# A change to a kernel

A Trainium2 kernel in raw Bass. Each change is traced through the code before it is run; then its result is given, and at the end why.

## The inputs

From the reference program:

~~~python
D_MODEL = 1024
BATCH = 1
SEQ = 512
DEPTH = 1
GLA_HEADS = 4
GLA_DK = 128
GLA_DV = 128
GLA_RANK = 16
GLA_TAU = 16.0
GLA_CHUNK = 64
CONV_CH = D_MODEL // 2
CONV_K = 3
SWA_Q_HEADS = 8
SWA_KV_HEADS = 2
SWA_HEAD_DIM = 64
SWA_WINDOW = 128
D_FF = 2816
FFN_CONV_K = 3
N_BRANCH = 3
EPS = 1e-6
MIX_SIZES = (
    GLA_HEADS * GLA_DK,
    GLA_HEADS * GLA_DK,
    GLA_HEADS * GLA_DV,
    GLA_HEADS * GLA_DV,
    GLA_RANK,
    CONV_CH,
    CONV_CH,
    CONV_CH,
    SWA_Q_HEADS * SWA_HEAD_DIM,
    SWA_KV_HEADS * SWA_HEAD_DIM,
    SWA_KV_HEADS * SWA_HEAD_DIM,
    N_BRANCH * D_MODEL,
)
D_IN_TOTAL = sum(MIX_SIZES)
N_META = 16
D_MIX = 2 * D_MODEL
HG_WIDTH = D_MIX // 2
HG_DK = 128
HG_HEADS = HG_WIDTH // 128
HG_DV = HG_WIDTH // HG_HEADS
HG_KEY = HG_HEADS * HG_DK
HG_CHUNK = 16
M2_WIDTH = D_MIX - HG_WIDTH
M2_HEADDIM = 64
M2_HEADS = M2_WIDTH // M2_HEADDIM
M2_STATE = 128
M2_GROUPS = 2
M2_HPG = M2_HEADS // M2_GROUPS
M2_GN = M2_GROUPS * M2_STATE
M2_CONV = 4
def setup_inputs(seed=0):
    out = dict(first_inputs(seed))
    for name, value in second_inputs(seed + 1).items():
        if name != "x":
            out[name + "_2"] = value
    return out
def setup_inputs(seed=0):
    import zlib
    import numpy as np
    out = dict(_drawn_inputs(seed))
    spreads = {}
    factors = {'gla_b_alpha': 8.0,
     'gla_norm_g': 7.108,
     'swa_sinks': 8.0,
     'g_ffn': 3.373,
     'hg_lb_logits_2': 8.0,
     'hg_norm_w_2': 3.248,
     'm2_conv_b_2': 3.42,
     'm2_d_2': 2.761,
     'ffn_conv_b_2': 4.798}
    for name, (base, spread) in spreads.items():
        noise = np.random.default_rng([zlib.crc32(name.encode()), seed]).standard_normal(out[name].shape)
        drawn = base * np.exp(spread * noise) if base else spread * noise
        out[name] = jnp.asarray(drawn.astype(out[name].dtype))
    for name, factor in factors.items():
        out[name] = (out[name] * factor).astype(out[name].dtype)
    return out
~~~

## The kernel

This version passes the check below. Parts that the changes do not touch are left out, as marked.

~~~python
from contextlib import ExitStack
import numpy as np
import concourse.bass as bass
from concourse import mybir
ALU = mybir.AluOpType
ACT = mybir.ActivationFunctionType
AXX = mybir.AxisListType.X
F32 = mybir.dt.float32
F32R = mybir.dt.float32r
I32 = mybir.dt.int32
P = 128
D = 1024
KD = D // P
SEQ = 512
META = 16
T2 = META + SEQ
BLK = 128
NBLK = SEQ // BLK
BANK = 512
EPS = 1e-6
GLA_H, GLA_C, GLA_RANK, GLA_TAU = 4, 64, 16, 16.0
SWA_G, SWA_T, SWA_HD, SWA_W = 2, 4, 64, 128
CONV_T = 4
FF = 2816
FT = FF // P
# ... lines 26 to 30 left out
USED = META - 2
UNIT = 128
PER = 8
RAW = 3
GA = KD * GLA_RANK
SPL = 3
AHEAD = SPL - 1
MERGE = [(m, br) for m in range(KD) for br in range(2)] + [(m, 2) for m in range(KD)]
# ... lines 39 to 59 left out
def plan():
    groups = []
    def full(kind, n, matrix, col, op="u", k=KD, k0=0, i0=0):
        groups.append((kind, n, [(matrix, k0 + i, col, op, i) for i in range(i0, i0 + k)]))
    o, at = {}, 0
# ... lines 65 to 86 left out
    hq, hf, hi, hg, mz, mx, mb, mc, dt = 0, 1024, 2048, 3072, 4096, 5120, 6144, 6400, 6656
# ... lines 88 to 95 left out
    for kind, t in SSM_ORDER:
# ... lines 97 to 107 left out
GROUPS, FIRST2 = plan()
NG = len(GROUPS)
FIRST_UNIT = [0]
# ... lines 111 to 114 left out
GROUP_OF = {(k, i): n for n, (k, i, _) in enumerate(GROUPS)}
ENDS = sorted({FIRST_UNIT[g + 1] - 1 for g in range(NG)}
              | {min(PER * (s + 1), len(UNITS)) - 1 for s in range(SLABS)})
END_NO = {u: n + 1 for n, u in enumerate(ENDS)}
# ... lines 119 to 123 left out
def slot_of(g):
    return g % SLOTS1 if g < FIRST2 else SLOTS1 + (g - FIRST2 + 1) % SLOTS2
# ... lines 126 to 133 left out
    kind = GROUPS[g][0]
    if g < FIRST2 or kind == "down2":
        return META, T2
    return (USED, T2) if kind in ("oh", "om", "up2", "hg", "mz") else (0, T2)
def base_of(g):
    n = columns(g)[1] - columns(g)[0]
    if g < FIRST2:
        return slot_of(g) * BANK
    first = 2 * BANK * (slot_of(g) - SLOTS1)
    return first if n <= BANK else first + BANK - halves(n)[0][1]
LINE = 64
def halves(n):
    half = 2 * -(-n // 4)
# ... lines 147 to 161 left out
def schedule():
    after = {g: [] for g in range(NG)}
# ... lines 164 to 189 left out
    last = GLA_H + HG_H - 1
# ... lines 191 to 193 left out
        after[g].sort(key=lambda s: s[0] == "prep")
# ... lines 195 to 199 left out
    for kind, which in (("wo", "g_ffn"), ("down", "norm1"), ("om", "norm2"), ("down2", "final")):
        at = [(1, k) if kind == "om" else k for k in range(KD)]
# ... lines 202 to 212 left out
    for where in [("mb", 0), ("mc", 0)] + SSM_ORDER:
# ... lines 214 to 232 left out
        at = after[GROUP_OF[where]]
        if where[0] == "om":
            at[0:0] = pieces
        else:
            early = [x for x in pieces if x[0] == "silu"]
            at[0:0] = early
            at.extend(x for x in pieces if x not in early)
    after[GROUP_OF[("mz", 0)]].append(("square_low", last))
    steps = [("ga_parts", 0)] + [("raw", ("g_mix", k)) for k in range(KD)] + [("slab", 0)]
    steps += [("square", ("g_mix", k)) for k in range(4)] + [("slab", 1)]
    steps += [("square", ("g_mix", k)) for k in range(4, KD)] + [("ga", 0)]
    for g in range(NG):
        if GROUPS[g][:2] == ("gv", 0):
            steps.append(("norm", "g_mix"))
        steps.append(("group", g))
# ... lines 248 to 257 stand in the diff
for _kind, _i in STEPS:
    _new = []
    if _kind == "head_d" and _i < GLA_H:
        _new = [("y", _i)]
    if _kind == "head_v":
        _new = [("v", _i - GLA_H)]
    if _kind == "ssm_v2":
        _new = [("v2", _i)]
    if _kind == "group":
        _k, _j, _ = GROUPS[_i]
        _new = {"cb": [("y", GLA_H + (_j if _k == "cb" else 0))], "y": [("m", _j[0])] if _k == "y" and _j[1] == 2 else [],
                "up": [("a", _j[0])] if _k == "up" and _j[1] else [],
                "up2": [("a2", _j[0])] if _k == "up2" and _j[1] else []}.get(_k, [])
    for _t in _new:
        TILE_NO[_t] = len(TILE_NO) + 1
# ... lines 273 to 278 left out
def program(nc, weights, w_ga, xT, metaT, params, consts, cmask, w_alpha, outT):
    with ExitStack() as ctx:
        def sb(name, shape, dt=F32, scope=ctx):
            return scope.enter_context(nc.sbuf_tensor(name, shape, dt))
        def sem(name):
            return ctx.enter_context(nc.semaphore(name))
        ps = ctx.enter_context(nc.psum_tensor("ps", [P, 8, BANK], F32))
        pf = ps[:].rearrange("p b n -> p (b n)")
        h_res = sb("h_res", [P, KD, T2])
# ... lines 288 to 290 left out
        w_hi = sb("w_hi", [P, SPL, PER * UNIT], F32R)
        w_lo = sb("w_lo", [P, SPL, PER * UNIT], F32R)
        par = sb("par", [P, NPAR])
        cst = sb("cst", [P, CW])
        ones = sb("ones", [P, P])
# ... lines 296 to 299 left out
        r_bc = sb("r_bc", [P, T2])
        gain1 = sb("gain1", [P, KD])
        full = sb("full", [P, 2, T2])
# ... lines 303 to 308 left out
        def pc(name, i=0, rows=P):
            return par[0:rows, PCOL[name] + i:PCOL[name] + i + 1]
        def carve(arena):
            at = [0]
# ... lines 313 to 335 left out
        a_hi = sb("a_hi", [P, FT, SEQ], F32R, s2)
        a_lo = sb("a_lo", [P, FT, SEQ], F32R, s2)
        ffn = sb("ffn", [P, 7, SEQ], F32, s2)
# ... lines 339 to 345 left out
        take, at = carve(arena1[:, :])
# ... lines 347 to 365 left out
        take, at = carve(arena2[:, :])
# ... lines 367 to 387 left out
        dt_t, ac_t, sp = (take(T2, at_=i * T2) for i in (3, 4, 9))
# ... lines 389 to 416 left out
        m_sq = take(2, T2, at_=o2)
        o2 += 2 * T2
        m_st = take(NBLK, P, at_=11 * T2)
        assert max(o2, hg_end) <= N3, (o2, hg_end, N3)
        par_in, cst_in, meta_in, alpha_in = sem("par_in"), sem("cst_in"), sem("meta_in"), sem("alpha_in")
        ga_in, ga_hi_ok, ga_lo_ok, ga_end, ga_ok = (sem("ga_" + x) for x in ("in", "hi", "lo", "end", "ok"))
        gain_in, x_in = sem("gain_in"), [sem(f"x_in{i}") for i in range(KD)]
        w_in = [sem(f"w_in{i}") for i in range(RAW)]
        w_hi_ok, w_lo_ok, unit_end = sem("w_hi_ok"), sem("w_lo_ok"), sem("unit_end")
        acc_free = [sem(f"acc_free{i}") for i in range(SLOTS1 + SLOTS2)]
        dve_chain, act_chain, zeroed = sem("dve_chain"), sem("act_chain"), sem("zeroed")
# ... lines 428 to 433 stand in the diff
        gate2_ok = sem("gate2_ok")
        gain1_ok, gate_ok, up_ok = sem("gain1_ok"), sem("gate_ok"), sem("up_ok")
        out_ok, out_done = sem("out_ok"), sem("out_done")
        tile_lo = sem("tile_lo")
        act_part, silu_ok, f_ok = sem("act_part"), sem("silu_ok"), sem("f_ok")
        negb_ok, lbd_ok, lbe_ok, lb_ok = sem("negb_ok"), sem("lbd_ok"), sem("lbe_ok"), sem("lb_ok")
        pa_ok, sp_ok, cum_ok, exp_ok, ready = (sem(x) for x in ("pa_ok", "sp_ok", "cum_ok", "exp_ok", "ready"))
        sq_hi_ok, sq_lo_ok = sem("head_square_hi"), sem("head_square_lo")
        sc_turned, sc_ok = sem("scores_turned"), sem("scores_ok")
        st_a, st_b, st_c, st_d = sem("st_a"), sem("st_b"), sem("st_c"), sem("st_d")
        attn_ok, tok_ok, state_ok, o_ok, r_ok = (sem(x) for x in ("attn_ok", "tok_ok", "state_ok", "o_ok", "r_ok"))
        sw_s, sw_m, sw_e, sw_p, sw_t, sw_pt, sw_o = (sem(f"swa_{x}") for x in
                                                     ("scores", "max", "exp", "prob", "turned", "probT", "out"))
        sv_t, sv_ok, sw_hi, sw_lo = sem("sv_turned"), sem("sv_ok"), sem("swa_hi"), sem("swa_lo")
        ssm_sem = {x: sem("ssm_" + x) for x in
# ... lines 449 to 451 left out
        def acc(g, rows=P):
            c0, c1 = columns(g)
            return pf[0:rows, base_of(g):base_of(g) + c1 - c0]
        def product_done(eng, g):
            eng.wait_ge(unit_end, group_end(g))
        def evacuated(eng, g):
            eng.wait_ge(acc_free[slot_of(g)], TURN[g] + 1)
        def sums(which):
            c0, c1 = norm_columns(which)
            first = 7 * BANK if c1 - c0 <= BANK else 7 * BANK - halves(c1 - c0)[0][1]
            return first, c1 - c0
        def residual_ready(eng, which, k):
            if which == "g_mix":
                eng.wait_ge(x_in[k], 16)
            elif which == "norm2":
                evacuated(eng, GROUP_OF[("om", (1, k))])
            else:
                evacuated(eng, GROUP_OF[({"g_ffn": "wo", "norm1": "down", "final": "down2"}[which], k)])
        def square_parts(n):
            if n < GLA_H:
                return g_osq, y_hi[:, n, :], y_lo[:, n, :]
            return h_osq[:, USED:], v_hi[:, n - GLA_H, :], v_lo[:, n - GLA_H, :]
        def main(v):
# ... lines 475 to 480 stand in the diff
            sp.dma_start(par[:, 0:KD], params[:, 0:KD]).then_inc(gain_in, 16)
            sp.dma_start(w_raw[:, RAW - 1, 0:GA], w_ga).then_inc(ga_in, 16)
            for k in range(KD):
                sp.dma_start(h_res[:, k, META:T2], x_v[:, k, :]).then_inc(x_in[k], 16)
            for s in range(SLABS):
                if s >= RAW:
                    sp.wait_ge(w_lo_ok, s - RAW + 1)
                if s == RAW - 1:
                    sp.wait_ge(ga_lo_ok, 1)
                n = min(PER, len(UNITS) - PER * s) * UNIT
                sp.dma_start(w_raw[:, s % RAW, 0:n], weights[s, :, 0:n]).then_inc(w_in[s % RAW], 16)
                if s == 0:
                    sp.dma_start(par[:, KD:], params[:, KD:]).then_inc(par_in, 16)
                if s == 2:
                    sp.dma_start(cst[:, :], consts[:, 0:CW]).then_inc(cst_in, 16)
                    sp.dma_start(seg64, consts[:, CW:CW + SEQ]).then_inc(cst_in, 16)
# ... lines 497 to 511 stand in the diff
                if t % 4 == 0:
                    return
                pool.wait_ge(ssm_sem["sq"], t + 1)
                if t % 4 > 1:
                    pool.wait_ge(ssm_sem["added"], 3 * (t // 4) + t % 4 - 1)
# ... lines 517 to 526 stand in the diff
            last_tiles()
        @block.tensor
        def _(pe):
            def mm(out, lhsT, rhs, start=True, stop=True):
                return nc.tensor.matmul(out, lhsT, rhs, start=start, stop=stop)
            def turn(out, x):
                k = x.shape[0]
                return nc.tensor.transpose(out, x, ident[0:k, 0:k])
            def group(g):
                kind, idx, units = GROUPS[g]
                c0, c1 = columns(g)
                if TURN[g]:
                    evacuated(pe, [k for k in range(g) if slot_of(k) == slot_of(g)][-1])
# ... lines 540 to 546 left out
                for n, (_, _, _, op, i) in enumerate(units):
# ... lines 548 to 551 left out
                    if n == 0 or u % PER == 0:
                        pe.wait_ge(w_lo_ok, s + 1)
                    if op == "u":
                        which = "g_mix" if g < GROUP_OF[("up", (0, 0))] else "g_ffn" if g < FIRST2 else (
                            "norm2" if kind == "up2" else "norm1")
                        hi, lo = u_hi[:, i, u_columns(which, c0, c1)], u_lo[:, i, u_columns(which, c0, c1)]
                        pe.wait_ge(u_lo_ok, KD * NORMS.index(which) + i + 1)
                    elif op[0] == "y":
                        hi, lo = y_hi[:, 4 * int(op[1]) + i, :], y_lo[:, 4 * int(op[1]) + i, :]
                        if op == "y2":
                            pe.wait_ge(sw_lo, SWA_G * NBLK)
                        else:
                            pe.wait_ge(tile_lo, TILE_NO[("y", 4 * int(op[1]) + i)])
                    elif op == "m":
                        hi, lo = m_hi[:, i, :], m_lo[:, i, :]
                        pe.wait_ge(tile_lo, TILE_NO[("m", i)])
                    elif op == "a":
                        hi, lo = a_hi[:, i, :], a_lo[:, i, :]
                        pe.wait_ge(tile_lo, TILE_NO[("a" if kind == "down" else "a2", i)])
                    else:
                        hi, lo = v_hi[:, i, c0 - USED:c1 - USED], v_lo[:, i, c0 - USED:c1 - USED]
                        pe.wait_ge(tile_lo, TILE_NO[("v" if kind == "oh" else "v2", i)])
                    wh, wl = w_hi[:, s % SPL, w:w + rows], w_lo[:, s % SPL, w:w + rows]
# ... lines 575 to 579 left out
                    if u in END_NO:
                        last.then_inc(unit_end, 1)
            def ga(_):
                pe.wait_ge(ga_lo_ok, 1)
                wh, wl = w_hi[:, SPL - 1, :], w_lo[:, SPL - 1, :]
                for k in range(KD):
                    at = u_columns("g_mix", META, T2)
                    hi, lo = u_hi[:, k, at], u_lo[:, k, at]
                    cols = slice(GLA_RANK * k, GLA_RANK * (k + 1))
                    pe.wait_ge(u_lo_ok, k + 1)
                    for j, (wt, x) in enumerate(((wh, hi), (wl, hi), (wh, lo))):
                        last = mm(ps[0:GLA_RANK, 6, :], wt[:, cols], x, start=(k == 0 and j == 0),
                                  stop=(k == KD - 1 and j == 2))
# ... lines 593 to 605 stand in the diff
                if which == "norm1":
                    pe.wait_ge(meta_sum, 1)
                    mm(ps[:, 5, 0:META], ones[:, :], ffn[:, 4, 0:META])
                    mm(ps[:, 6, :], ones[:, :], r_bc[:, 0:SEQ])
                    pe.wait_ge(scaled_sum, 1)
                    mm(ps[:, 7, :], ones[:, :], ffn[:, 0, :]).then_inc(sum_ok, 1)
                    return
                for a, b in halves(n):
                    last = mm(pf[:, first + a:first + b], ones[:, :], r_bc[:, a:b])
                last.then_inc(sum_ok, 1)
            def prep(n):
                if n < GLA_H:
# ... lines 618 to 622 left out
                    mm(ps[:, 7, :], wal[0:GLA_RANK, n * P:(n + 1) * P], ga_sb[0:GLA_RANK, :]).then_inc(pa_ok, 1)
            def head_a(n):
# ... lines 625 to 633 left out
                for b in range(NBLK):
                    at = b * BLK
# ... lines 636 to 682 left out
            def head_d(n):
                gla = n < GLA_H
                pe.wait_ge(sq_lo_ok, n + 1)
                _, hi, lo = square_parts(n)
# ... lines 687 to 699 left out
            def swa_a(n):
# ... lines 701 to 708 left out
                for i in range(2):
                    for g in range(SWA_G):
                        lo = slice(SWA_HD * g, SWA_HD * (g + 1))
# ... lines 712 to 725 left out
            def swa_c(n):
# ... lines 727 to 730 left out
                for i in range(2):
                    js = range(1 if b == 0 else 0, 2)
                    at = (2 * th + i) * BLK
                    for j in js:
                        for g in range(SWA_G):
                            lo = slice(SWA_HD * g, SWA_HD * (g + 1))
# ... lines 737 to 749 left out
            def ssm_bc(g):
# ... lines 751 to 761 left out
                mm(ps[0:META, 7, 128:144], m_bc[g][:, 0:META], m_bc[2 + g][:, 0:META]).then_inc(S["bct"], 1)
# ... lines 763 to 791 left out
            def ssm_c(t):
# ... lines 793 to 795 left out
                for b in range(NBLK):
                    out = [ps[rows, 4, b * P:(b + 1) * P] for rows in side]
                    for i, rows in enumerate(side):
                        mm(out[i], m_xt[:, 0, b, rows], m_at[:, i, b, :], stop=False)
                    for i, rows in enumerate(side):
                        mm(out[i], m_st[:, b, rows], m_er[:, i, META + b * BLK:META + (b + 1) * BLK], start=False)
                for i, rows in enumerate(side):
                    last = mm(ps[rows, 7, 288:304], m_xtm[0:META, 0, rows], m_atm[0:META, i, :])
                last.then_inc(S["C"], 1)
            def ssm_sum(g):
                pe.wait_ge(S["added"], 3 * (g + 1))
                pe.wait_ge(S["attn"], 5 if g == 0 else M2_T)
                pe.wait_ge(S["state"], 5 if g == 0 else M2_T)
                mm(ps[:, 5, :], ones[:, :], m_sq[:, g, META:T2])
# ... lines 810 to 822 stand in the diff
            chain = [0]
            table = [None]
            def f(out, in_, func, **k):
                if func in (ACT.Tanh, ACT.Sigmoid, ACT.Silu):
                    table[0] = func
                return nc.scalar.activation(out, in_, func, **k)
            def exp_ln():
                if table[0] != "exp_ln":
                    nc.scalar.preload_act_table_set("natural_log_exp_and_others")
                    table[0] = "exp_ln"
            def link(ins):
                chain[0] += 1
                ins.then_inc(act_chain, 1)
                act.wait_ge(act_chain, chain[0])
            split = [0]
            def split_weights(g):
                split_until(min(SLABS, (FIRST_UNIT[g + 1] - 1) // PER + AHEAD + 1))
            def split_until(until):
                for s in range(split[0], until):
# ... lines 842 to 845 left out
                    if s >= SPL:
                        act.wait_ge(unit_end, slab_end(s - SPL))
                    f(w_hi[:, s % SPL, 0:n], w_raw[:, s % RAW, 0:n], ACT.Copy).then_inc(w_hi_ok, 1)
                split[0] = max(split[0], until)
            def group(g):
                split_weights(g)
                kind, i, _ = GROUPS[g]
                if kind in ("gr", "hg"):
                    if kind == "gr" and i:
                        act.wait_ge(tile_lo, TILE_NO[("y", GLA_H + i - 1)])
# ... lines 856 to 859 left out
                    f(c_a if kind == "gr" else h_thg[:, USED:], gate, ACT.Tanh, scale=0.5).then_inc(act_part, 1)
                elif kind == "hf":
                    evacuated(act, g)
                    f(f2[i % 2], f2[i % 2], ACT.Tanh, scale=0.5).then_inc(act_part, 1)
                elif kind == "hq":
# ... lines 865 to 867 left out
                    f(h_thq, q2[i % 2], ACT.Tanh, scale=0.5).then_inc(act_part, 1)
                elif kind == "gate" and i[1] != 1:
                    gate_tanh(g)
                elif kind in ("up", "up2"):
                    j, half = i
                    c = FT * half + j
                    a = "a" if kind == "up" else "a2"
                    if half:
                        act.wait_ge(up_ok, j + 1 + (0 if kind == "up" else FT))
                        f(ffn[:, 4 + j % 2, :], ffn[:, (j % 2) * 2, :], ACT.Silu).then_inc(silu_ok, 1)
                    dst = ffn[:, (j % 2) * 2 + half, :]
                    if j >= 2:
                        act.wait_ge(tile_lo, TILE_NO[(a, j - 2)])
                    evacuated(act, g)
                    x = full[:, g % 2, 0:columns(g)[1] - columns(g)[0]]
                    if kind == "up":
                        f(dst, x, ACT.Identity, scale=pc("fconv", 3 * c + 2)).then_inc(act_part, 1)
                    else:
                        f(dst, x[:, META - USED:], ACT.Identity, scale=pc("fconv2", 3 * c + 2),
                          bias=pc("fconvb2", c)).then_inc(act_part, 1)
                elif kind == "dt":
# ... lines 889 to 895 left out
                    f(sp[0:M2_R, :], sp[0:M2_R, :], ACT.Ln, bias=ones[0:M2_R, 0:1]).then_inc(ssm_sem["dt"], 1)
                elif kind == "mz":
# ... lines 898 to 900 left out
                    f(full[:, i % 2, USED:], m_z[i % 2][:, USED:], ACT.Tanh, scale=0.5).then_inc(act_part, 1)
# ... lines 902 to 904 left out
            def gate_tanh(g):
                gate = mrg[:, KD + MERGE.index(GROUPS[g][1]) % 2, :]
                evacuated(act, g)
                f(gate, gate, ACT.Tanh, scale=0.5).then_inc(gate_ok, 1)
# ... lines 909 to 914 left out
            def ga_parts(_):
                exp_ln()
                act.wait_ge(ga_in, 16)
                f(w_hi[:, SPL - 1, 0:GA], w_raw[:, RAW - 1, 0:GA], ACT.Copy).then_inc(ga_hi_ok, 1)
            def raw(which_k):
# ... lines 920 to 922 left out
                if (which, k) == ("norm1", 0):
                    act.wait_ge(gain1_ok, 1)
                residual_ready(act, which, k)
                c0, c1 = norm_columns(which)
                f(u_hi[:, k, u_columns(which, c0, c1)], h_res[:, k, c0:c1], ACT.Identity, scale=gain_of(which, k)).then_inc(u_hi_ok, 1)
            def raw_meta(_):
                act.wait_ge(meta_in, 16)
                for k in range(KD):
                    last = f(u_hi[:, k, 0:META], h_res[:, k, 0:META], ACT.Identity, scale=pc("norm1", k))
                last.then_inc(meta_hi_ok, 1)
            def root(out, x, n):
                link(f(out, x, ACT.Ln, scale=1.0 / n, bias=pc("eps")))
# ... lines 935 to 940 stand in the diff
                n = c1 - c0
                out = full[:, k % 2, 0:n] if k else r_bc[:, 0:n]
                if which == "norm2" and k:
                    act.wait_ge(tile_lo, TILE_NO[("v2", M2_T - 1)])
                    out = m_y[:, k, 0:n]
# ... lines 946 to 952 stand in the diff
                        act.wait_ge(sq2_added, k - 2)
                    f(ffn[:, 1 + k % 2 if k else 0, :], h_res[:, k, c0:c1], ACT.Square, scale=pc("g_final", k))\
                        .then_inc(sq2_ok, 1)
                    if k == 0:
                        act.wait_ge(meta_in, 16)
# ... lines 958 to 969 stand in the diff
                act.wait_ge(sum_ok, i + 1)
                if which == "norm1":
                    f(r_bc[:, 0:META], ps[:, 5, 0:META], ACT.Ln, scale=1.0 / D, bias=pc("eps"))
# ... lines 973 to 984 stand in the diff
            def prep(n):
                if n >= GLA_H:
                    split_weights(GROUP_OF[("hg", n - GLA_H)] + 1)
                else:
                    exp_ln()
                    act.wait_ge(pa_ok, n + 1)
                    if n == 0:
                        act.wait_ge(negb_ok, 1)
                    x = ps[:, 7, :]
                    link(f(gt1, x, ACT.Abs, bias=pc("b_alpha", n)))
                    link(f(gt1, gt1, ACT.Exp, scale=-1.0))
                    f(gt1, gt1, ACT.Ln, bias=ones[:, 0:1])
                    f(gt2, x, ACT.Relu, scale=-1.0, bias=negb[:, n:n + 1]).then_inc(sp_ok, 1)
# ... lines 998 to 1003 left out
                    f(gcum, gcum, ACT.Exp, scale=-s).then_inc(exp_ok, 1)
            def prep_ln(n):
                exp_ln()
                act.wait_ge(f_ok, n - GLA_H + 1)
                f(lf2, f2[n % 2], ACT.Ln).then_inc(sp_ok, 1)
            def prep_exp(n):
# ... lines 1010 to 1014 left out
                f(h_mid, h_mid, ACT.Exp).then_inc(exp_ok, 1)
# ... lines 1016 to 1029 left out
            def head_c(n):
                gla = n < GLA_H
                act.wait_ge(st_c, n + 1)
                if n:
                    act.wait_ge(tile_lo, TILE_NO[("y", n - 1) if n <= GLA_H else ("v", n - 1 - GLA_H)])
# ... lines 1035 to 1044 left out
                x, hi, _ = square_parts(n)
                f(hi, x, ACT.Copy).then_inc(sq_hi_ok, 1)
# ... lines 1047 to 1059 left out
            def swa_a(n):
# ... lines 1061 to 1069 left out
                f(s_small[:, 4, :], s_small[:, 2, :], ACT.Exp).then_inc(sw_e, 1)
# ... lines 1071 to 1083 left out
            def ssm_bc(g):
                act.wait_ge(S["bct"], g + 1)
                if g == 0:
                    act.wait_ge(tile_lo, TILE_NO[("v", HG_H - 1)])
# ... lines 1088 to 1090 left out
            def ssm_a(t):
                act.wait_ge(S["A"], t + 1)
                for i in range(2):
# ... lines 1094 to 1097 left out
                    last = f(m_atm[0:META, i, :], ps[0:META, 7, 16 * i:16 * i + 16], ACT.Relu, scale=-1.0,
                             bias=m_colm[0:META, 0, 2 * t + i:2 * t + i + 1])
# ... lines 1100 to 1104 left out
                f(m_dtm[0:META, :], m_dtm[0:META, :], ACT.Exp).then_inc(S["exp"], 1)
                for i in range(2):
                    h = 2 * t + i
                    for b in range(NBLK):
                        last = f(m_at[:, i, b, :], ps[:, 4 + i, b * BLK:(b + 1) * BLK], ACT.Relu, scale=-1.0,
                                 bias=m_cols[:, 0, b, h:h + 1])
                link(last)
                f(m_atm[0:META], m_atm[0:META], ACT.Exp, scale=-1.0)
                f(m_at, m_at, ACT.Exp, scale=-1.0).then_inc(S["decay"], 1)
            def ssm_sq(t):
                act.wait_ge(S["gated"], t + 1)
                out = m_z[t % 2] if t % 4 else m_sq[:, t // 4, :]
                f(out[:, USED:], m_y[:, t, USED:], ACT.Square).then_inc(S["sq"], 1)
                if t == M2_T - 1:
                    exp_ln()
            def ssm_v2(t):
                product_done(act, GROUP_OF[("oh", KD - 1)])
                act.wait_ge(S["gated"], t + 1)
                f(v_hi[:, t, :], m_y[:, t, USED:], ACT.Identity, scale=pc("m2norm", t)).then_inc(S["v2hi"], 1)
            def ssm_sum(g):
                exp_ln()
                act.wait_ge(S["sum"], g + 1)
# ... lines 1127 to 1129 left out
                f(r[:, USED:], r[:, USED:], ACT.Exp, scale=-0.5).then_inc(S["r"], 1)
            stages = {"ga_parts": ga_parts, "raw": raw, "raw_meta": raw_meta, "slab": lambda s: split_until(s + 1), "square": square, "norm": norm, "bounds": bounds, "group": group_and_slab, "prep": prep, "prep_ln": prep_ln, "prep_exp": prep_exp, "slab_behind": slab_behind, "gate_tanh": gate_tanh, "head_a": head_a, "head_b": head_b, "head_c": head_c,
# ... lines 1132 to 1139 left out
        def _(dve):
# ... lines 1141 to 1143 left out
            def link(ins):
                chain[0] += 1
                ins.then_inc(dve_chain, 1)
                dve.wait_ge(dve_chain, chain[0])
            def tt(out, a, b, op):
                return V.tensor_tensor(out, a, b, op)
# ... lines 1150 to 1155 left out
            def scaled(out, x, s, r):
                return V.scalar_tensor_tensor(out=out, in0=x, scalar=s, in1=r, op0=ALU.mult, op1=ALU.mult)
            def twice_silu(out, th, x):
                return V.scalar_tensor_tensor(out=out, in0=th, scalar=1.0, in1=x, op0=ALU.add, op1=ALU.mult)
            def parts(hi, lo, x):
                link(V.tensor_copy(hi, x))
                tt(lo, x, hi, ALU.subtract).then_inc(tile_lo, 1)
            low = [0]
            def low_weights(g):
                low_until(min(SLABS, (FIRST_UNIT[g + 1] - 1) // PER + AHEAD + 1))
            def low_until(until):
                for s in range(low[0], until):
                    n = min(PER, len(UNITS) - PER * s) * UNIT
                    dve.wait_ge(w_hi_ok, s + 1)
                    tt(w_lo[:, s % SPL, 0:n], w_raw[:, s % RAW, 0:n], w_hi[:, s % SPL, 0:n], ALU.subtract)\
                        .then_inc(w_lo_ok, 1)
                low[0] = max(low[0], until)
            def ga_parts(_):
                link(V.memset(ones[:, :], 1.0))
                V.tensor_copy(ones_r[:, :], ones[:, 0:1]).then_inc(zeroed, 1)
# ... lines 1176 to 1179 left out
            def finish_up():
# ... lines 1181 to 1188 left out
                if kind == "up":
                    link(madd(dst[:, 1:], x[:, 0:SEQ - 1], pc("fconv", 3 * c + 1), dst[:, 1:]))
                    last = madd(dst[:, 2:], x[:, 0:SEQ - 2], pc("fconv", 3 * c), dst[:, 2:])
                else:
                    o = META - USED
                    link(madd(dst, x[:, o - 1:o - 1 + SEQ], pc("fconv2", 3 * c + 1), dst))
                    last = madd(dst, x[:, o - 2:o - 2 + SEQ], pc("fconv2", 3 * c), dst)
                if not half:
                    last.then_inc(up_ok, 1)
                    return
                link(last)
                dve.wait_ge(silu_ok, j + 1 + (0 if kind == "up" else FT + M2_T + 2 * M2_G))
                link(mul(ffn[:, 6, :], ffn[:, 4 + j % 2, :], dst))
# ... lines 1202 to 1207 stand in the diff
                    low_weights(g)
                free = acc_free[slot_of(g)]
                x = acc(g)
                n = columns(g)[1] - columns(g)[0]
                r = r_bc[:, USED:T2] if kind in ("hg", "mz") else r_bc[:, 0:n]
                product_done(dve, g)
                if g in ROOT_AT:
                    dve.wait_ge(rstd_ok, NORMS.index(ROOT_AT[g]) + 1)
                if g == 0:
                    mul(ga_sb[0:GLA_RANK, :], ps[0:GLA_RANK, 6, :], r[0:GLA_RANK, :]).then_inc(ga_ok, 1)
                if kind == "gq":
                    if i:
                        dve.wait_ge(st_a, i)
                    scaled(qf1, x, float(P) ** -0.5, r).then_inc(free, 1)
                elif kind == "gk":
                    mul(kf1, x, r).then_inc(free, 1)
                elif kind in ("gv", "hi"):
                    if i:
                        dve.wait_ge(st_a, i if kind == "gv" else GLA_H + i)
                    mul(vf1 if kind == "gv" else vf2, x, r).then_inc(free, 1)
# ... lines 1228 to 1239 left out
                elif kind == "sq":
                    scaled(s_q[:, i, :], x, float(SWA_HD) ** -0.5, r).then_inc(free, 1)
# ... lines 1242 to 1246 left out
                elif kind == "gate":
                    mul(mrg[:, KD + MERGE.index(i) % 2, :], x, r).then_inc(free, 1)
# ... lines 1249 to 1261 left out
                elif kind == "y":
                    m, br = i
                    dve.wait_ge(gate_ok, MERGE.index(i) + 1)
                    gate, part, more = mrg[:, KD + MERGE.index(i) % 2, :], mrg[:, m, :], mrg[:, KD + 2, :]
                    twice_silu(more if br else part, gate, x).then_inc(free, 1)
# ... lines 1267 to 1278 left out
                elif kind in ("down", "oh", "down2"):
                    c0, c1 = columns(g)
                    tile = h_res[:, i, c0:c1]
                    tt(tile, x, tile, ALU.add).then_inc(free, 1)
                elif kind in ("up", "up2"):
                    mul(full[:, g % 2, 0:n], x, r).then_inc(free, 1)
                    pending[0] = g
                elif kind == "dt":
                    rows = slice(0, M2_R)
                    mul(sp[rows, :], x[rows, :], r[rows, :]).then_inc(free, 1)
# ... lines 1289 to 1302 left out
            def om_add(i):
# ... lines 1304 to 1309 left out
                tt(tile, tile, om_r[:, c0:c1], ALU.add).then_inc(acc_free[slot_of(g)], 1)
            def hf_fin(i):
                dve.wait_ge(act_part, PART_NO[GROUP_OF[("hf", i)]])
                link(V.tensor_scalar(f2[i % 2], f2[i % 2], lb1[:, i:i + 1], lb[:, i:i + 1], ALU.mult, ALU.add))
                V.tensor_scalar(k2, f2[i % 2], -1.0, 1.0, ALU.mult, ALU.add).then_inc(f_ok, 1)
            def conv_tile(kind, i):
                return {"mb": m_bc[i % 2], "mc": m_bc[2 + i % 2], "mx": m_x[:, i % 2, :]}[kind]
            def conv1(which):
# ... lines 1318 to 1321 left out
                madd(dst[:, 3:], x[:, 0:T2 - 3], pc("m2conv", 4 * c), dst[:, 3:]).then_inc(S["conv"], 1)
# ... lines 1323 to 1325 left out
            def raw(which_k):
# ... lines 1327 to 1332 left out
                at = u_columns(which, c0, c1)
                V.scalar_tensor_tensor(out=u_lo[:, k, at], in0=h_res[:, k, c0:c1], scalar=gain_of(which, k),
                                       in1=u_hi[:, k, at], op0=ALU.mult, op1=ALU.subtract).then_inc(u_lo_ok, 1)
# ... lines 1336 to 1342 left out
            def square(which_k):
# ... lines 1344 to 1347 left out
                if k and which != "norm2" and (which, k) != ("final", KD - 1):
                    dve.wait_ge(sq_ok, KD * i + k + 1)
                    tt(r_bc[:, 0:n], r_bc[:, 0:n], full[:, k % 2, 0:n], ALU.add).then_inc(sq_added, 1)
                if which == "norm1" and k:
                    dve.wait_ge(sq2_ok, k + 1)
                    tt(ffn[:, 0, :], ffn[:, 0, :], ffn[:, 1 + k % 2, :], ALU.add).then_inc(sq2_added, 1)
                if which == "norm1" and k == 0:
                    dve.wait_ge(meta_sq, 1)
                    V.tensor_reduce(ffn[:, 4, 0:META], ffn[:, 3, 0:KD * META].rearrange("p (k t) -> p t k", t=META),
                                    AXX, ALU.add).then_inc(meta_sum, 1)
                if which == "norm1" and k == KD - 1:
                    dve.wait_ge(sq_added, (KD - 1) * (i + 1))
                    dve.wait_ge(sq2_added, KD - 1)
                    madd(ffn[:, 0, :], r_bc[:, 0:n], EPS, ffn[:, 0, :]).then_inc(scaled_sum, 1)
            def add_squares(which):
                i = NORMS.index(which)
                c0, c1 = norm_columns(which)
                total = r_bc[:, 0:c1 - c0]
                for k in range(1, KD):
                    dve.wait_ge(sq_ok, KD * i + k + 1)
                    tt(total, total, m_y[:, k, 0:c1 - c0], ALU.add).then_inc(sq_added, 1)
# ... lines 1369 to 1378 stand in the diff
                    taps = slice(PCOL["m2conv"], PCOL["m2convb"] + 12)
                    V.tensor_scalar(par[:, taps], par[:, taps], 0.5, None, ALU.mult)
                    mul(gain1[:, :], par[:, PCOL["g_final"]:PCOL["g_final"] + KD],
                        par[:, PCOL["norm1"]:PCOL["norm1"] + KD]).then_inc(gain1_ok, 1)
                    V.tensor_scalar(negb, par[:, PCOL["b_alpha"]:PCOL["b_alpha"] + GLA_H], -1.0, None, ALU.mult)\
                        .then_inc(negb_ok, 1)
            def bounds(_):
                a, b = PCOL["lb0"], PCOL["lb1"]
                tt(lb, par[:, b:b + HG_H], par[:, a:a + HG_H], ALU.subtract).then_inc(lbd_ok, 1)
                dve.wait_ge(lbe_ok, 1)
                link(V.tensor_scalar(lb, lb, 1.0, None, ALU.add))
                link(V.reciprocal(lb, lb))
                link(V.tensor_scalar(lb1, lb, -0.5, 0.5, ALU.mult, ALU.add))
                tt(lb, lb, lb1, ALU.add).then_inc(lb_ok, 1)
# ... lines 1393 to 1405 left out
            def prep(n):
                if n < GLA_H:
                    dve.wait_ge(act_part, PART_NO[GROUP_OF[("gr", n)]])
# ... lines 1409 to 1419 left out
                    tt(e[2], cum, bc(cum[:, :, GLA_C - 1], GLA_C), ALU.subtract).then_inc(cum_ok, 1)
# ... lines 1421 to 1439 left out
                dve.wait_ge(act_part, PART_NO[GROUP_OF[("hq", i)]])
# ... lines 1441 to 1470 left out
                dve.wait_ge(act_part, PART_NO[GROUP_OF[("hg", i)]])
                gate = h_gate[:, i % 2, USED:]
                twice_silu(gate, h_thg[:, USED:], gate).then_inc(gate2_ok, 1)
            def prep_sum(n):
# ... lines 1475 to 1478 left out
                tt(whole[:, :, 0:HG_S], whole[:, :, 0:HG_S], bc(h_mid, HG_S), ALU.subtract).then_inc(cum_ok, 1)
# ... lines 1480 to 1488 left out
            def head_b(n):
# ... lines 1490 to 1496 left out
                first = 1 if gla else 0
# ... lines 1498 to 1505 left out
            def square_low(n):
                dve.wait_ge(sq_hi_ok, n + 1)
                x, hi, lo = square_parts(n)
                tt(lo, x, hi, ALU.subtract).then_inc(sq_lo_ok, 1)
            def head_v(n):
# ... lines 1511 to 1515 left out
                hi, lo = (y_hi[:, i, :], y_lo[:, i, :]) if gla else (v_hi[:, i, :], v_lo[:, i, :])
# ... lines 1517 to 1520 left out
            def swa_a(n):
# ... lines 1522 to 1534 left out
                tt(pairs(s_small[:, 2, :]), sink, pairs(s_small[:, 0, :]), ALU.subtract).then_inc(sw_m, 1)
# ... lines 1536 to 1539 left out
            def swa_c(n):
# ... lines 1541 to 1544 left out
                hi = y_hi[:, to, b * BLK:(b + 1) * BLK]
                link(V.tensor_copy(hi, x))
                tt(y_lo[:, to, b * BLK:(b + 1) * BLK], x, hi, ALU.subtract).then_inc(sw_lo, 1)
            def ssm_dt(_):
# ... lines 1549 to 1551 left out
                V.scalar_tensor_tensor(out=ac_st[0:M2_R, :], in0=ac_hi[0:M2_R, :], scalar=minus_low, in1=ac_t[0:M2_R, :],
                                       op0=ALU.mult, op1=ALU.add).then_inc(S["stack"], 1)
# ... lines 1554 to 1618 left out
            stages = {"ga_parts": ga_parts, "raw": raw, "raw_meta": raw_meta, "slab": lambda s: low_until(s + 1), "square": square, "add_squares": add_squares, "norm": norm, "bounds": bounds, "second_start": second_start, "group": group, "prep": prep, "prep_sum": prep_sum, "head_a": head_a, "head_b": head_b,
# ... lines 1620 to 1651 left out
    for u, (name, k, col, _, _) in enumerate(UNITS):
# ... lines 1653 to 1692 left out
    out = nc.dram_tensor("outT", (D, SEQ), F32, kind="ExternalOutput").ap()
# ... lines 1694 to 1696 left out
~~~

## The check

Each version is built for the chip and then run in the instruction-level simulator with its race detector on. The run must end, and the outputs must be finite and agree with the reference within bounds. A version can fail by a data race, a semaphore race, a deadlock, NaN or inf, wrong values, a read of memory that it has not written, or a refusal by the build. The simulator fills memory that was never written with NaN and refuses most reads of bytes that still belong to an earlier tile. The race detector takes semaphore waits and drains, with what follows from them, as order. Queue order serves between TensorE's matmuls and transposes, except in the row-tile case below; on another engine it does not order a compute instruction's write after an earlier compute instruction's read, whatever the distance. It also counts as data races, when nothing orders them, two engines on one PSUM bank and 32-partition quadrant, reads included; two matmuls from different row tiles of one tiling mode into one bank and quadrant; and two Pool instructions in which different Q7 cores both read or both write the same 16 partitions, the cores being counted from each operand's start partition. A wait on an engine's compute instruction covers its earlier compute instructions. Most reads of SBUF or PSUM bytes last written under another tensor's name are refused, padding included.

## Change 1, to the kernel above

~~~diff
--- before.py
+++ after.py
@@ -248,10 +248,11 @@
         steps.extend(after[g])
     return steps
 STEPS = schedule()
+LAST_PARTS = (slice(0, SEQ // 2), slice(SEQ // 2, SEQ))
+POOL_TILES = 3
 NORMS = ["g_mix", "g_ffn", "norm1", "norm2", "final"]
 SUMS_AT = {GROUP_OF[("gv", 0)]: ("g_mix", 0), GROUP_OF[("up", (0, 0))]: ("g_ffn", 5),
-           GROUP_OF[("hf", 0)]: ("norm1", 6), GROUP_OF[("up2", (0, 1))]: ("norm2", 3),
-           GROUP_OF[("down2", KD - 1)]: ("seven", 12)}
+           GROUP_OF[("hf", 0)]: ("norm1", 6), GROUP_OF[("up2", (0, 1))]: ("norm2", 3)}
 ROOT_AT = {0: "g_mix", GROUP_OF[("up", (0, 0))]: "g_ffn", GROUP_OF[("hf", 0)]: "norm1",
            GROUP_OF[("up2", (0, 0))]: "norm2"}
 TILE_NO = {}
@@ -428,6 +429,7 @@
         sq_ok, sq_added, sum_ok, rstd_ok = sem("sq_ok"), sem("sq_added"), sem("sum_ok"), sem("rstd_ok")
         sq2_ok, sq2_added, meta_sq, meta_sum = sem("sq2_ok"), sem("sq2_added"), sem("meta_sq"), sem("meta_sum")
         first_rstd, scaled_sum = sem("first_rstd"), sem("scaled_sum")
+        half_end, last_ok, last_sq, last_sum, last_rstd = (sem("last_" + x) for x in ("half", "tile", "square", "sum", "root"))
         final_g, final_r, out2_ok = sem("final_gained"), sem("final_root"), sem("out2_ok")
         u_hi_ok, u_lo_ok = sem("u_hi_ok"), sem("u_lo_ok")
         meta_hi_ok, meta_lo_ok = sem("meta_hi_ok"), sem("meta_lo_ok")
@@ -475,6 +477,12 @@
             return v[:, META:T2].rearrange("p (b t) -> p b t", t=BLK)
         def gain_of(which, k):
             return gain1[:, k:k + 1] if which == "norm1" else pc(which, k)
+        def last_acc(part):
+            first, c = base_of(NG - 1) + BANK * part, LAST_PARTS[part]
+            return pf[:, first:first + c.stop - c.start]
+        def last_sums(part):
+            return ps[:, 7 - 2 * part, LAST_PARTS[part]]
+        out_v = outT.rearrange("(k p) t -> p k t", p=P)
         @block.sync
         def _(sp):
             x_v = xT.rearrange("(k p) t -> p k t", p=P)
@@ -497,15 +505,12 @@
                     sp.dma_start(msk[:, :], cmask).then_inc(cst_in, 16)
                     sp.dma_start(wal[0:GLA_RANK, :], w_alpha).then_inc(alpha_in, 16)
                     sp.dma_start(h_res[:, :, 0:META], metaT.rearrange("(k p) t -> p k t", p=P)).then_inc(meta_in, 16)
-            out_v = outT.rearrange("(k p) t -> p k t", p=P)
-            for k in (2, 3, 4, 0, 5, 6, 1, 7):
-                if k < 2:
-                    sp.wait_ge(out2_ok, k + 1)
-                    sp.dma_start(out_v[:, k, :], ffn[:, k, :]).then_inc(out_done, 16)
-                else:
-                    sp.wait_ge(out_ok, k - 1)
-                    sp.dma_start(out_v[:, k, :], h_res[:, k, META:T2]).then_inc(out_done, 16)
-            sp.wait_ge(out_done, 16 * KD)
+            n = KD - POOL_TILES
+            for part, c in enumerate(LAST_PARTS):
+                for k0, k1 in ((3, 5), (5, 7), (7, 8)):
+                    sp.wait_ge(out_ok, n * part + k1 - POOL_TILES)
+                    sp.dma_start(out_v[:, k0:k1, c], h_res[:, k0:k1, META + c.start:META + c.stop]).then_inc(out_done, 16)
+            sp.wait_ge(out_done, 16 * 10)
         @block.gpsimd
         def _(pool):
             def ssm_sq(t):
@@ -517,10 +522,11 @@
                 total = m_sq[:, t // 4, USED:]
                 nc.gpsimd.tensor_tensor(total, total, m_z[t % 2][:, USED:], ALU.add).then_inc(ssm_sem["added"], 1)
             def last_tiles():
-                pool.wait_ge(final_g, 2)
-                pool.wait_ge(final_r, 1)
-                for k in range(2):
-                    nc.gpsimd.tensor_tensor(ffn[:, k, :], ffn[:, k, :], r_bc[:, 0:SEQ], ALU.mult).then_inc(out2_ok, 1)
+                pool.wait_ge(final_g, POOL_TILES)
+                for part, c in enumerate(LAST_PARTS):
+                    pool.wait_ge(final_r, part + 1)
+                    for k in range(POOL_TILES):
+                        nc.gpsimd.tensor_tensor(ffn[:, k, c], ffn[:, k, c], r_bc[:, c], ALU.mult).then_inc(out2_ok, 1)
             for kind, i in STEPS:
                 if kind == "ssm_sq":
                     ssm_sq(i)
@@ -593,13 +599,36 @@
                 last.then_inc(ga_end, 1)
             def seven_squares():
                 pe.wait_ge(sq_added, (KD - 1) * NORMS.index("final") + KD - 2)
-                mm(ps[:, 7, :], ones[:, :], r_bc[:, 0:SEQ], stop=False)
-            def last_square():
-                pe.wait_ge(sq_ok, KD * len(NORMS))
-                mm(ps[:, 7, :], ones[:, :], full[:, (KD - 1) % 2, 0:SEQ], start=False).then_inc(sum_ok, 1)
+                for part, c in enumerate(LAST_PARTS):
+                    mm(last_sums(part), ones[:, :], r_bc[:, c], stop=False)
+            def last_square(part):
+                pe.wait_ge(last_sq, part + 1)
+                c = LAST_PARTS[part]
+                mm(last_sums(part), ones[:, :], full[:, (KD - 1) % 2, c], start=False).then_inc(last_sum, 1)
+            def last_group(_):
+                g = NG - 1
+                units = GROUPS[g][2]
+                evacuated(pe, [k for k in range(g) if slot_of(k) == slot_of(g)][-1])
+                for part, c in enumerate(LAST_PARTS):
+                    for n, (_, _, _, _, i) in enumerate(units):
+                        u = FIRST_UNIT[g] + n
+                        s, w = u // PER, UNIT * (u % PER)
+                        if part == 0 and n == 12:
+                            seven_squares()
+                        if part == 1 and n == 6:
+                            last_square(0)
+                        if n == 0 or u % PER == 0:
+                            pe.wait_ge(w_lo_ok, s + 1)
+                        hi, lo = a_hi[:, i, c], a_lo[:, i, c]
+                        pe.wait_ge(tile_lo, TILE_NO[("a2", i)])
+                        wh, wl = w_hi[:, s % SPL, w:w + P], w_lo[:, s % SPL, w:w + P]
+                        for j, (wt, x) in enumerate(((wh, hi), (wl, hi), (wh, lo))):
+                            last = mm(last_acc(part), wt, x, start=(n == 0 and j == 0), stop=(n == len(units) - 1 and j == 2))
+                        if part and u in END_NO:
+                            last.then_inc(unit_end, 1)
+                    if part == 0:
+                        last.then_inc(half_end, 1)
             def norm(which):
-                if which == "seven":
-                    return seven_squares()
                 first, n = sums(which)
                 pe.wait_ge(zeroed, 1)
                 pe.wait_ge(sq_added, (KD - 1) * (NORMS.index(which) + 1))
@@ -810,13 +839,15 @@
                 mm(ps[:, 6, 384:386], ones[:, :], m_sq[:, g, USED:META]).then_inc(S["sum"], 1)
             def last_norm(which):
                 if which == "final":
-                    last_square()
+                    last_square(1)
             stages = {"norm": last_norm, "ga": ga, "group": group, "prep": prep, "head_a": head_a, "head_b": head_b,
                       "head_c": head_c, "head_d": head_d, "swa_v": lambda _: swa_v(), "swa_a": swa_a,
                       "swa_b": swa_b, "swa_c": swa_c, "ssm_dt": lambda _: ssm_dt(), "ssm_bc": ssm_bc,
                       "ssm_a": ssm_a, "ssm_b": ssm_b, "ssm_c": ssm_c, "ssm_sum": ssm_sum}
             for kind, i in STEPS:
-                if kind in stages:
+                if (kind, i) == ("group", NG - 1):
+                    last_group(i)
+                elif kind in stages:
                     stages[kind](i)
         @block.scalar
         def _(act):
@@ -935,6 +966,10 @@
                 return f(out, out, ACT.Exp, scale=-0.5)
             def square(which_k):
                 which, k = which_k
+                if which == "final" and k == 0:
+                    exp_ln()
+                if which == "final" and k == KD - 1:
+                    return
                 i = NORMS.index(which)
                 residual_ready(act, which, k)
                 c0, c1 = norm_columns(which)
@@ -946,7 +981,7 @@
                 elif k >= 3:
                     act.wait_ge(sq_added, (KD - 1) * i + k - 2)
                 f(out, h_res[:, k, c0:c1], ACT.Square).then_inc(sq_ok, 1)
-                if which == "final" and k < 2:
+                if which == "final" and k < POOL_TILES:
                     f(ffn[:, k, :], h_res[:, k, META:T2], ACT.Identity, scale=pc("final", k)).then_inc(final_g, 1)
                 if which == "norm1":
                     if k >= 3:
@@ -958,12 +993,13 @@
                         f(ffn[:, 3, 0:KD * META].rearrange("p (k t) -> p k t", t=META), h_res[:, :, 0:META],
                           ACT.Square).then_inc(meta_sq, 1)
             def norm(which):
+                if which == "final":
+                    return last_norm()
                 i = NORMS.index(which)
                 c0, c1 = norm_columns(which)
                 first, n = sums(which)
-                if which != "final":
-                    split_weights({"g_mix": GROUP_OF[("gv", 0)], "g_ffn": GROUP_OF[("up", (0, 0))],
-                                   "norm1": FIRST2, "norm2": GROUP_OF[("up2", (0, 0))]}[which])
+                split_weights({"g_mix": GROUP_OF[("gv", 0)], "g_ffn": GROUP_OF[("up", (0, 0))],
+                               "norm1": FIRST2, "norm2": GROUP_OF[("up2", (0, 0))]}[which])
                 exp_ln()
                 if which == "g_mix":
                     act.wait_ge(par_in, 16)
@@ -973,12 +1009,22 @@
                     link(f(r_bc[:, META:T2], ps[:, 7, :], ACT.Ln, scale=1.0 / D, bias=pc("eps2")))
                     f(r_bc[:, :], r_bc[:, :], ACT.Exp, scale=-0.5).then_inc(rstd_ok, 1)
                     root(e2[:, 3, META:T2], ps[:, 6, :], D).then_inc(first_rstd, 1)
-                elif which == "final":
-                    link(f(r_bc[:, 0:n], ps[:, 7, :], ACT.Ln, scale=1.0 / D, bias=pc("eps")))
-                    f(ps[:, 6, :], r_bc[:, 0:n], ACT.Exp, scale=-0.5).then_inc(rstd_ok, 1)
-                    f(r_bc[:, 0:n], r_bc[:, 0:n], ACT.Exp, scale=-0.5).then_inc(final_r, 1)
                 else:
                     root(r_bc[:, 0:n], pf[:, first:first + n], D).then_inc(rstd_ok, 1)
+            def last_norm():
+                act.wait_ge(sq_added, (KD - 1) * NORMS.index("final") + KD - 3)
+                for part, c in enumerate(LAST_PARTS):
+                    tile = h_res[:, KD - 1, META + c.start:META + c.stop]
+                    act.wait_ge(last_ok, part + 1)
+                    f(full[:, (KD - 1) % 2, c], tile, ACT.Square).then_inc(last_sq, 1)
+                    act.wait_ge(last_sum, part + 1)
+                    link(f(r_bc[:, c], last_sums(part), ACT.Ln, scale=1.0 / D, bias=pc("eps")))
+                    f(ps[:, 6, c], r_bc[:, c], ACT.Exp, scale=-0.5).then_inc(last_rstd, 1)
+                    f(r_bc[:, c], r_bc[:, c], ACT.Exp, scale=-0.5).then_inc(final_r, 1)
+                for part, c in enumerate(LAST_PARTS):
+                    for k0, k1 in ((0, 2), (2, POOL_TILES)):
+                        act.wait_ge(out2_ok, POOL_TILES * part + k1)
+                        nc.scalar.dma_start(out_v[:, k0:k1, c], ffn[:, k0:k1, c]).then_inc(out_done, 16)
             def bounds(_):
                 act.wait_ge(lbd_ok, 1)
                 f(lb, lb, ACT.Exp).then_inc(lbe_ok, 1)
@@ -1202,6 +1248,8 @@
                 parts(a_hi[:, j, :], a_lo[:, j, :], ffn[:, 6, :])
             def group(g):
                 finish_up()
+                if g == NG - 1:
+                    return low_weights(g)
                 kind, i, units = GROUPS[g]
                 late = kind == "om" or (kind, i) in (("mz", 4), ("mz", 7))
                 if not late:
@@ -1369,10 +1417,16 @@
                     dve.wait_ge(sq_added, (KD - 1) * i + k)
             def norm(which):
                 if which == "final":
-                    dve.wait_ge(rstd_ok, NORMS.index(which) + 1)
-                    for k in range(2, KD):
-                        scaled(h_res[:, k, META:T2], h_res[:, k, META:T2], pc(which, k), ps[:, 6, :])\
-                            .then_inc(out_ok, 1)
+                    for part, c in enumerate(LAST_PARTS):
+                        at = slice(META + c.start, META + c.stop)
+                        if part == 0:
+                            dve.wait_ge(half_end, 1)
+                        else:
+                            product_done(dve, NG - 1)
+                        tt(h_res[:, KD - 1, at], last_acc(part), h_res[:, KD - 1, at], ALU.add).then_inc(last_ok, 1)
+                        dve.wait_ge(last_rstd, part + 1)
+                        for k in range(POOL_TILES, KD):
+                            scaled(h_res[:, k, at], h_res[:, k, at], pc(which, k), ps[:, 6, c]).then_inc(out_ok, 1)
                 if which == "g_mix":
                     dve.wait_ge(par_in, 16)
                     V.memset(g_attn, 0.0)
~~~

### Trace

1. The hunks, in diff order.
- Constants: adds `LAST_PARTS` (columns 0:256 and 256:512) and `POOL_TILES = 3`; drops the "seven" entry of `SUMS_AT`.
- Semaphores: `half_end`, `last_ok`, `last_sq`, `last_sum`, `last_rstd`.
- Helpers: `last_acc(part)` in two neighbouring banks; `last_sums` in bank 7 columns 0:256 and bank 5 columns 256:512; `out_v` is moved up.
- SP: six output DMAs from `h_res` tiles 3..7, then a wait for 160.
- Pool: six half-tile multiplies in `ffn` tiles 0..2.
- PE: split `seven_squares`, `last_square(part)`, new `last_group`.
- ACT: `exp_ln` moves to final square 0; square 7 is skipped; `final_g` covers three tiles; `last_norm` has four DMAs.
- DVE: group NG-1 only prepares weights; the final norm evacuates and scales per half.

2. Weight slots under two passes. `last_group` walks its 22 units twice and increments `unit_end` only when `part` is 1. Do the 22 units fit in SPL = 3 slabs? Counts follow from the shapes. The first mix has 58 column tiles times 8 = 464, y 24 times 4 = 96, wo 64, up 352 and down 176. The second has h* 256, mz/mx/mb/mc 160, dt 8, oh 64, om 64, up2 352 and down2 176. Every term is a multiple of 8. Parts of `plan()` are left out, so this is a count from shapes. With U a multiple of 8, the last group starts at offset 2 of slab S-3 and takes 6+8+8 units in slabs S-3, S-2 and S-1. These occupy three distinct slots.

3. Filling those slots. Group NG-2 ends at U-23, in slab S-3, so `split_weights` and `low_weights` reach min(S, S-3+3) = S already there. Slab S-1 needs `slab_end(S-4)`, which lies before the end of NG-2. It does not need the last group. Nothing overwrites slab S-3 afterwards, so part 1 finds it intact. No deadlock arises from the missing part-0 increments. In part 1 the ends U-17, U-9 and U-1 increment in order, and `group_end(NG-1)` is met.

4. Accumulator banks. down2 has 512 columns, so `base_of` gives the first bank of a two-bank slot. Part 0 uses b columns 0:256, part 1 uses b+1 columns 0:256. The second bank was last used by a wide group of that slot. `evacuated(pe, ...)` waits for the slot's last user, and DVE's earlier evacuations precede it. The values of `SLOTS2` are left out; the two-bank formula and the use of banks 4 to 7 by heads and sums point to banks 0..3. DVE reads b after `half_end` while PE writes b+1: different banks.

5. Sums. At part 0, n = 12, PE waits `sq_added` >= 28+6 = 34. DVE adds final k = 1..6, and the four earlier norms give 28, so 34 is reachable without tile 7. It then opens bank 7 and bank 5 with `start=True`. Could opening one clear the other? The Trainium skill's PSUM page limits the clear to the output's own 2 KiB bank and quadrants, so no. `last_square(0)` and `last_square(1)` follow with `start=False` on the same columns, and accumulate.

6. Is bank 5 newly exposed to an old reader? Its last printed earlier user is `ssm_sum`, read by ACT. ACT's final squares come later, DVE adds them, and PE waits 34. That chain orders ACT's reads before the write.

7. Part 0 cycle. PE finishes 22 units, `half_end` = 1. DVE adds into `h_res` tile 7, `last_ok` = 1. ACT squares, `last_sq` = 1. PE at part 1, n = 6 runs `last_square(0)`, `last_sum` = 1. ACT takes the root, `last_rstd` = 1, and DVE scales tiles 3..7. PE's remaining 16 units need nothing from DVE, since weights and a2 tiles are ready. Part 1: `unit_end` final, `last_ok` = 2, `last_sq` = 2, then the norm step's `last_square(1)`, `last_sum` = 2. No cycle.

8. Does ACT's part-1 write of bank 6 meet DVE's part-0 reads of it? DVE issues five `scaled` before the part-1 `tt`. ACT waits `last_ok` >= 2, and that wait covers DVE's earlier reads. Ordered. ACT's reads of bank 7 run while PE writes only b+1; `last_square(1)` writes bank 5 and ACT reads it after `last_sum` = 2.

9. Buffers. `full[:, 1]` was last read for k = 5; ACT waits 28+5 = 33, exactly that add. `r_bc[:, c]` is rewritten after `last_sum`, later than both `seven_squares` reads. ACT then reads `r_bc[:, c]` into bank 6 and rewrites it in place without a wait. That is a write after a read on one queue, which the stated rule looks strict about. The removed lines held exactly this pair, `f(ps[:, 6, :], r_bc...)` then `f(r_bc..., r_bc...)`, in a version that ran clean under this detector. Halving the columns adds no new conflict between them; a small doubt stays, since no semaphore separates them.

10. `ffn[:, 2, :]` is a new target. Its last up2 use is j = 21, half 0: DVE taps, then ACT Silu. DVE waits `silu_ok` before down2 evacuation, and ACT's `residual_ready("final", 2)` waits that evacuation. Both the DVE writes and the ACT read are ordered. `final_g` reaches 3, Pool waits 3. Pool then waits `final_r` 1 and 2; ACT's part-1 `r_bc` write touches other columns than Pool's part-0 reads. All operands are SBUF, as GpSimd needs, and start at partition 0.

11. Counts of removed items. `sq_ok` for final now ends at 32+7 = 39; DVE's last wait is 32+6+1 = 39. ACT's square 7 returns before `residual_ready`, so the missing `acc_free` increment has no printed waiter. `sum_ok` and `rstd_ok` are no longer awaited at index 4. DVE lines 1344 to 1347 are left out. The table load at final k = 0 comes after the last up2 Silu; no Tanh or Silu follows.

12. Outputs. SP waits `out_ok` 2, 4, 5, then 7, 9, 10; DVE increments five per part in tile order 3..7. ACT waits `out2_ok` 2, 3, 5, 6; Pool makes six. Six SP and four ACT DMAs give 160, matching `16 * 10`, with only that total awaited. The tiles 0..7 and both halves are each written once.

13. Could a two-tile half DMA clash with part-1 writes between its rows? The columns are disjoint: 16:272 against 272:528. The start of the kernel already writes `h_res[:, :, 0:META]` by DMA beside reads of columns META:T2, with no order between them, so strided patterns are compared by their bytes. `ffn` halves are likewise disjoint. ACT may issue DMAs by HWDGE.

14. DVE scaling. `scaled` on tile 7 reads what `tt` wrote, through `last_ok`, ACT, PE and `last_rstd`. ACT's square reads of tiles 3..6 precede `last_rstd` too. One PSUM input and one SBUF input are legal.

15. Weighing. No fault was found. The riskiest piece is the double walk over three weight slabs, closed by the offset of 2 and `split_weights` reaching S at NG-2. Next is bank 6 reuse, closed by `act.wait_ge(last_ok, part + 1)`. Residual doubt lies in the unit count and the left-out lines. The forecast is a pass.

Verdict before the run: it passes the check (chance of passing: 86 in 100).

### Result

The version passed the check. It also gave the right result on a Trainium2 chip.

## Why change 1 passed

A near version failed with a data race:

~~~text
PsumBankConflict: PSUM bank conflict (core 0): DVE READ(ps) and the earlier PE WRITE(ps) both use PSUM bank 2, partitions 0-31, and nothing orders them: the earlier instruction is PE instruction #10404 and engine DVE is only synchronized with PE instructions through #10386.
Prior Instruction I-14150 :  PE Matmult out=[dt.float32@ps_set+1280:[[4096, 128], [1, 256]]] in=[dt.float32r@a_lo_set+2816:[[11264, 128], [1, 256]], dt.float32r@w_hi_set+896:[[3072, 128], [1, 128]]] start_tensor_calc=False stop_tensor_calc=False tile_size=(128, 128) tile_position=(0, 0)  update:S[unit_end]++1
[cut]
~~~

From that version to this one (the hunks that bear on the fault; one other is left out):

~~~diff
--- before.py
+++ after.py
@@ -478,4 +478,9 @@
         def gain_of(which, k):
             return gain1[:, k:k + 1] if which == "norm1" else pc(which, k)
+        def last_acc(part):
+            first, c = base_of(NG - 1) + BANK * part, LAST_PARTS[part]
+            return pf[:, first:first + c.stop - c.start]
+        def last_sums(part):
+            return ps[:, 7 - 2 * part, LAST_PARTS[part]]
         out_v = outT.rearrange("(k p) t -> p k t", p=P)
         @block.sync
@@ -595,14 +600,14 @@
             def seven_squares():
                 pe.wait_ge(sq_added, (KD - 1) * NORMS.index("final") + KD - 2)
-                mm(ps[:, 7, :], ones[:, :], r_bc[:, 0:SEQ], stop=False)
+                for part, c in enumerate(LAST_PARTS):
+                    mm(last_sums(part), ones[:, :], r_bc[:, c], stop=False)
             def last_square(part):
                 pe.wait_ge(last_sq, part + 1)
                 c = LAST_PARTS[part]
-                mm(ps[:, 7, c], ones[:, :], full[:, (KD - 1) % 2, c], start=False).then_inc(last_sum, 1)
+                mm(last_sums(part), ones[:, :], full[:, (KD - 1) % 2, c], start=False).then_inc(last_sum, 1)
             def last_group(_):
                 g = NG - 1
                 units = GROUPS[g][2]
                 evacuated(pe, [k for k in range(g) if slot_of(k) == slot_of(g)][-1])
-                out = acc(g)
                 for part, c in enumerate(LAST_PARTS):
                     for n, (_, _, _, _, i) in enumerate(units):
@@ -619,5 +624,5 @@
                         wh, wl = w_hi[:, s % SPL, w:w + P], w_lo[:, s % SPL, w:w + P]
                         for j, (wt, x) in enumerate(((wh, hi), (wl, hi), (wh, lo))):
-                            last = mm(out[:, c], wt, x, start=(n == 0 and j == 0), stop=(n == len(units) - 1 and j == 2))
+                            last = mm(last_acc(part), wt, x, start=(n == 0 and j == 0), stop=(n == len(units) - 1 and j == 2))
                         if part and u in END_NO:
                             last.then_inc(unit_end, 1)
@@ -1419,5 +1424,5 @@
                         else:
                             product_done(dve, NG - 1)
-                        tt(h_res[:, KD - 1, at], acc(NG - 1)[:, c], h_res[:, KD - 1, at], ALU.add).then_inc(last_ok, 1)
+                        tt(h_res[:, KD - 1, at], last_acc(part), h_res[:, KD - 1, at], ALU.add).then_inc(last_ok, 1)
                         dve.wait_ge(last_rstd, part + 1)
                         for k in range(POOL_TILES, KD):
~~~

The easiest place to break is the overlap this change creates: DVE drains columns 0:256 of the last tile while PE computes columns 256:512. DVE waits only `half_end`, so nothing orders its read with the matmuls of part 1's first six units. What keeps it right is `first, c = base_of(NG - 1) + BANK * part, LAST_PARTS[part]`: part 0 lies in bank 2, part 1 in bank 3.

The near version wrote `out[:, c]` and read `acc(NG - 1)[:, c]`, both halves in one bank. Its message names a PE write at ps+1280 = 2·512 + 256, that is bank 2, columns 256 up. The source `a_lo_set+2816` = 5·512 + 256 is tile 5 of part 1. That is PE #10404, while DVE is synchronized only through #10386, 18 matmuls (six units) earlier, which fits the end of part 0. DVE's instruction is not named; likely it is the part-0 `tt`.

The deciding rule is the check's: two engines may not use one bank and 32-partition quadrant unordered, disjoint columns included. The Trainium skill's PSUM page says the same collision raises a hardware error on trn2, with wrong data for readers.

`last_sums` also separates banks 7 and 5. No run tests that split alone: not run.

The trace in hindsight. The forecast was right. Step 4 decided it: part 1 goes to b+1 while DVE reads b after `half_end`. Step 4's banks 0..3 were a guess; the near message puts the first bank at 2, so the pair is 2 and 3. Step 2 rested on an unprinted `plan()`; the message's `w_hi_set+896` = 7·128 at tile 5 confirms offset 2. Step 6 rested on partly left-out `ssm_sum` lines. Step 9's doubt about ACT rewriting `r_bc[:, c]` after reading it is settled for the check by the pass, and the chip run gave the right result. Step 15 ranked the weight walk riskiest, whereas the near run shows the accumulator bank was.

To carry over. When a PSUM tile is split by columns so that one engine drains a half while PE still writes the other, check that the halves lie in different banks (or quadrants), since disjoint columns of one bank still conflict.
